# A change to a kernel

A Trainium2 kernel in raw Bass. Each change is traced through the code before it is run; then its result is given, and at the end why.

## The inputs

From the reference program:

~~~python
D_MODEL = 1024
BATCH = 1
SEQ = 256
DEPTH = 1
NORM_EPS = 1e-5
GLA_HEADS = 4
GLA_DK = 128
GLA_DV = 256
GLA_GATE_RANK = 16
GLA_TAU = 16.0
GLA_CHUNK = 64
SWA_Q_HEADS = 16
SWA_KV_HEADS = 2
SWA_GROUP = SWA_Q_HEADS // SWA_KV_HEADS
SWA_HEAD_DIM = 64
SWA_WINDOW = 128
ROPE_THETA = 10000.0
N_EXPERTS = 32
TOP_K = 4
D_FF = D_MODEL
SWIGLU_LIMIT = 7.0
SWIGLU_ALPHA = 1.702
MOE_BLOCK = 256
SPLIT_SIZES = (
    GLA_HEADS * GLA_DK,
    GLA_HEADS * GLA_DK,
    GLA_HEADS * GLA_DV,
    GLA_HEADS * GLA_DV,
    GLA_GATE_RANK,
    SWA_Q_HEADS * SWA_HEAD_DIM,
    SWA_KV_HEADS * SWA_HEAD_DIM,
    SWA_KV_HEADS * SWA_HEAD_DIM,
    D_MODEL,
    D_MODEL,
)
D_IN = sum(SPLIT_SIZES)
kernel_name = "hybrid_gla_swa_sink_moe"
_drawn_inputs = setup_inputs
def setup_inputs(seed: int = 0) -> dict:
    key = jax.random.key(seed)
    ks = jax.random.split(key, 20)
    f32 = jnp.float32
    L = DEPTH
    def nrm(k, shape, scale):
        return jax.random.normal(k, shape, f32) * scale
    return {
        "x": nrm(ks[0], (BATCH, SEQ, D_MODEL), 1.0),
        "g_mix": 1.0 + nrm(ks[1], (L, D_MODEL), 0.02),
        "w_in": nrm(ks[2], (L, D_MODEL, D_IN), D_MODEL ** -0.5),
        "b_in": nrm(ks[3], (L, D_IN), 0.02),
        "w_gla_gate": nrm(ks[4], (L, GLA_GATE_RANK, GLA_HEADS * GLA_DK), GLA_GATE_RANK ** -0.5),
        "b_gla_gate": nrm(ks[5], (L, GLA_HEADS * GLA_DK), 0.5),
        "g_gla_head": 1.0 + nrm(ks[6], (L, GLA_DV), 0.02),
        "w_gla_out": nrm(ks[7], (L, GLA_HEADS * GLA_DV, D_MODEL), (GLA_HEADS * GLA_DV) ** -0.5),
        "sinks": nrm(ks[8], (L, SWA_Q_HEADS), 1.0),
        "w_swa_out": nrm(ks[9], (L, SWA_Q_HEADS * SWA_HEAD_DIM, D_MODEL), (SWA_Q_HEADS * SWA_HEAD_DIM) ** -0.5),
        "w_out": nrm(ks[10], (L, D_MODEL, D_MODEL), D_MODEL ** -0.5),
        "g_ffn": 1.0 + nrm(ks[11], (L, D_MODEL), 0.02),
        "w_router": nrm(ks[12], (L, D_MODEL, N_EXPERTS), D_MODEL ** -0.5),
        "b_router": nrm(ks[13], (L, N_EXPERTS), 0.01),
        "w_e1": nrm(ks[14], (L, N_EXPERTS, D_MODEL, 2 * D_FF), D_MODEL ** -0.5),
        "b_e1": nrm(ks[15], (L, N_EXPERTS, 2 * D_FF), 0.01),
        "w_e2": nrm(ks[16], (L, N_EXPERTS, D_FF, D_MODEL), D_FF ** -0.5),
        "b_e2": nrm(ks[17], (L, N_EXPERTS, D_MODEL), 0.01),
        "g_final": 1.0 + nrm(ks[18], (D_MODEL,), 0.02),
    }
def setup_inputs(seed=0):
    import zlib
    import numpy as np
    out = dict(_drawn_inputs(seed))
    spreads = {}
    factors = {'g_gla_head': 3.36, 'sinks': 3.502, 'b_e1': 8.0, 'b_e2': 8.0, 'g_final': 2.907}
    for name, (base, spread) in spreads.items():
        noise = np.random.default_rng([zlib.crc32(name.encode()), seed]).standard_normal(out[name].shape)
        drawn = base * np.exp(spread * noise) if base else spread * noise
        out[name] = __import__('jax').numpy.asarray(drawn.astype(out[name].dtype))
    for name, factor in factors.items():
        out[name] = (out[name] * factor).astype(out[name].dtype)
    return out
~~~

## The kernel

This version passes the check below. Parts that the changes do not touch are left out, as marked.

~~~python
from contextlib import ExitStack
import numpy as np
import concourse.bass as bass
from concourse import mybir
ALU = mybir.AluOpType
ACT = mybir.ActivationFunctionType
F32 = mybir.dt.float32
F32R = mybir.dt.float32r
BF16 = mybir.dt.bfloat16
U32 = mybir.dt.uint32
I32 = mybir.dt.int32
AX_X = mybir.AxisListType.X
P = 128
D = 1024
SEQ = 256
# ... lines 16 to 23 left out
QH, HD = 16, 64
# ... lines 25 to 30 left out
NE = 32
# ... lines 32 to 37 left out
BW = 512
NSLOT = 16
SLOTW = 2048
# ... lines 41 to 44 left out
CHW = 2 * SLOTW
NCHUNK = NSLOT // 2
CH1, CH2 = 4, 2
CH = CH1 + CH2
UNROLL = 4
# ... lines 50 to 52 left out
PLACE = [6, 7, 4, 5, 0, 1, 2, 3, 8, 9, 10, 11]
HELD = len(PLACE)
EARLY = [c for c in range(HELD) if RING0 // 2 <= PLACE[c] < NCHUNK]
MIDDLE = sorted((c for c in range(HELD) if PLACE[c] < RING0 // 2), key=PLACE.__getitem__)
# ... lines 57 to 59 left out
def place(n):
    return PLACE[n % HELD]
# ... lines 62 to 87 left out
def tables():
    t = np.zeros((P, NTAB), np.float32)
    p = np.arange(P)[:, None]
    t[:, T_ID:T_ID + P] = np.eye(P)
    s = np.arange(SEQ)[None, :]
    t[:, T_SWA:T_SWA + SEQ] = np.where((s > p) & (s <= p + P), 0.0, NEG)
    t[:, T_DIAG:T_DIAG + 32] = np.arange(32)[None, :] >= p % 32
    inv = np.float32(10000.0) ** (-np.arange(HALF, dtype=np.float32) / np.float32(HALF))
    for i in range(TT):
        ang = (np.arange(P, dtype=np.float32) + np.float32(P * i))[:, None] * inv[None, :]
        t[:, T_COS + i * HALF:T_COS + (i + 1) * HALF] = np.cos(ang)
        t[:, T_SIN + i * HALF:T_SIN + (i + 1) * HALF] = np.sin(ang)
    t[:, T_TRI:T_TRI + P] = p < np.arange(P)[None, :]
    t[:, T_ONE:T_ONE + P] = 1.0
    t[:, T_IOTA:T_IOTA + SLOTS] = np.arange(SLOTS)[None, :]
    t[:, T_THR:T_THR + PASSES] = np.arange(PASSES)[None, :] * SLOTS
    t[:, T_THR] = -1.0
    t[:, T_HOT:T_HOT + NE] = np.arange(NE)[None, :] == p % NE
    return t
def program(nc, x, wblk, wskv, wgate, cv, rows, brow, tab, wrout, be1, be2, gfin, wexp, out):
    with ExitStack() as ctx:
# ... lines 109 to 120 left out
        ring = sb("ring", [P, NSLOT * SLOTW])
        EXT = sb("EXT", [P, (HELD - NCHUNK) * CHW])
        EXT0, EXT1, EXT2 = (EXT[:, n * CHW:(n + 1) * CHW] for n in range(3))
        HT = EXT0[:, 0:SLOTW].rearrange("p (k t) -> p k t", k=KT)
        GV = EXT0[:, SLOTW:CHW].rearrange("p (i d) -> p i d", i=TT)
        GR = EXT1[:, 0:SLOTW].rearrange("p (i d) -> p i d", i=TT)
        X = EXT1[:, SLOTW:CHW].rearrange("p (i d) -> p i d", i=TT)
        SQ = EXT2[:, 0:SLOTW].rearrange("p (i d) -> p i d", i=TT)
        SQR = EXT2[:, SLOTW:CHW].rearrange("p (i d) -> p i d", i=TT)
# ... lines 130 to 147 left out
        def in_tail(n):
            tail[0] += n
            assert tail[0] <= NSLOT * SLOTW
            return ring[:, tail[0] - n:tail[0]]
# ... lines 152 to 187 left out
        def slot(s, rounded=False):
            return slots_R[s][:] if rounded else ring[:, s * SLOTW:(s + 1) * SLOTW]
# ... lines 190 to 210 left out
        END0, END1 = (ring[:, PLACE[c] * CHW:(PLACE[c] + 1) * CHW] for c in range(2))
# ... lines 212 to 222 left out
        XT = XTf.rearrange("p (k c) -> p k c", k=KT)
        REST = [XTf, Y]
        KVf = KVRAW.rearrange("p i d -> p (i d)")
        KDf = KD.rearrange("p i d -> p (i d)")
        MIX = [SIG[:, 0:BW], SIG[:, BW:D], KVf, KDf]
        GB = [PTf[:, 0:BW], PTf[:, BW:D], PTf[:, D:D + BW], KTf]
        PS = ctx.enter_context(nc.psum_tensor("PS", [P, 8, 512], F32))
        def bk(b, w=512, p=P):
            return PS[0:p, b, 0:w]
        x_in, ident_in, tab_in, cv_in, row_in = sem("x_in"), sem("ident_in"), sem("tab_in"), sem("cv_in"), sem("row_in")
        be_in, gfin_in = sem("be_in"), sem("gfin_in")
        unit_in = [sem(f"unit_in{q}") for q in range(len(W_SLOTS))]
        hi_ready = sem("hi_ready")
        lo_v, lo_p = sem("lo_v"), sem("lo_p")
        first_used = sem("first_used")
        bias_in = [sem(f"bias_in{q}") for q in range(2)]
        pj_full = [sem(f"pj_full{b}") for b in range(NPJ)]
        pj_free = [sem(f"pj_free{b}") for b in range(NPJ)]
        ssq0, var0, sd0 = sem("ssq0"), sem("var0"), sem("sd0")
        diag_ready, rsr_full, xt_full, ht_raw, ht_hi, ht_ready = (
            sem("diag_ready"), sem("rsr_full"), sem("xt_full"), sem("ht_raw"), sem("ht_hi"), sem("ht_ready"))
        lr_full, lr_ready, z_full, z_ready = sem("lr_full"), sem("lr_ready"), sem("z_full"), sem("z_ready")
        qrot_ready, qt_full, qt_ready = sem("qrot_ready"), sem("qt_full"), sem("qt_ready")
        krot_ready, kt_full, kt_ready = sem("krot_ready"), sem("kt_full"), sem("kt_ready")
        gate_neg, gate_sp, decay_in, decay_out = sem("gate_neg"), sem("gate_sp"), sem("decay_in"), sem("decay_out")
        gla_ops, gla_sc, gla_pt, gla_o, gla_sq, gla_var, gla_sd, gla_oa = (
            sem("gla_ops"), sem("gla_sc"), sem("gla_pt"), sem("gla_o"), sem("gla_sq"), sem("gla_var"), sem("gla_sd"), sem("gla_oa"))
        gla_zero = sem("gla_zero")
        gr_sig, gr_ready, gr_last = sem("gr_sig"), sem("gr_ready"), sem("gr_last")
        oat_full, oat_hi, oat_lo = sem("oat_full"), sem("oat_hi"), sem("oat_lo")
        obt_hi, obt_lo = sem("obt_hi"), sem("obt_lo")
        sw_s, sw_masked, sw_max, sw_exp = sem("sw_s"), sem("sw_masked"), sem("sw_max"), sem("sw_exp")
        sw_t, sw_ptA, sw_ptV, sw_o = sem("sw_t"), sem("sw_ptA"), sem("sw_ptV"), sem("sw_o")
        sw_rd, sw_p = sem("sw_rd"), sem("sw_p")
        x_in1 = sem("x_in1")
        rsf, xg_ready, out_a = sem("rsf"), sem("xg_ready"), sem("out_a")
        gr_half, be2_ready, tri_ready = sem("gr_half"), sem("be2_ready"), sem("tri_ready")
        rsb_full, xs_ready = sem("rsb_full"), sem("xs_ready")
        mix_ready, mix_hi, mix_lo = sem("mix_ready"), sem("mix_hi"), sem("mix_lo")
        ssq1, var1, sd1, xnT_full, xnT_ready, lgp_full, lgp_ready, lg_full = (
            sem("ssq1"), sem("var1"), sem("sd1"), sem("xnT_full"), sem("xnT_ready"), sem("lgp_full"), sem("lgp_ready"),
            sem("lg_full"))
        top_ready, eg_ready, mask_ready, rank_full, gat_ready, gatT_full, gatT_ready, np_ready = (
            sem("top_ready"), sem("eg_ready"), sem("mask_ready"), sem("rank_full"), sem("gat_ready"), sem("gatT_full"), sem("gatT_ready"), sem("np_ready"))
        slot_in = [sem(f"slot_in{s}") for s in range(HELD)]
        half_in = sem("half_in")
        c3_in, c4_in = sem("c3_in"), sem("c4_in")
        half_used = sem("half_used")
        resid_done, cnt_read = sem("resid_done"), sem("cnt_read")
        chunk_used = sem("chunk_used")
        sel_ready, xg_full, xt_ready = sem("sel_ready"), sem("xg_full"), sem("xt_ready")
        u_read, glu_ready, sgm_ready, act_ready = sem("u_read"), sem("glu_ready"), sem("sgm_ready"), sem("act_ready")
        y_ready, at_full, at_ready = sem("y_ready"), sem("at_full"), [sem(f"at_ready{h}") for h in range(2)]
        selg_ready, selT_full, selT_a, selT_b = sem("selg_ready"), sem("selT_full"), sem("selT_a"), sem("selT_b")
        sele_ready, be1_ready = sem("sele_ready"), sem("be1_ready")
        xp1, rest1, xp2, xp3 = sem("xp1"), sem("rest1"), sem("xp2"), sem("xp3")
        moe_done, xf_ready, ssqf, varf, sdf, out_ready, out_done = (
            sem("moe_done"), sem("xf_ready"), sem("ssqf"), sem("varf"), sem("sdf"), sem("out_ready"), sem("out_done"))
        scattered = sem("scattered")
        qt_cp, selg_raw, lin_ready = sem("qt_cp"), sem("selg_raw"), sem("lin_ready")
        dve_step, act_step = sem("dve_step"), sem("act_step")
        block = ctx.enter_context(nc.Block())
        def w_slot(u):
            return (u - (NU - len(W_SLOTS))) % len(W_SLOTS)
        def w_unit(u, rounded=False):
            return slot(W_SLOTS[w_slot(u)], rounded)[:, 0:unit_width(u)]
        def h_unit(u, rounded=False):
            return slot(H_SLOTS[(u - (NU - len(H_SLOTS))) % len(H_SLOTS)], rounded)[:, 0:unit_width(u)]
        def unit_width(u):
            return KH * (SKVW if BLOCKS[u // 2] == "skv" else BW)
        def split_done(eng, u):
            eng.wait_ge(lo_v, u + 1)
            if u == 0:
                eng.wait_ge(lo_p, 1)
        def landed(eng, u):
            fills = sum(w_slot(n) == w_slot(u) for n in range(u + 1))
            eng.wait_ge(unit_in[w_slot(u)], 16 * fills)
        def slot_of(c):
            s = place(c)
            if s < NCHUNK:
# ... lines 303 to 315 stand in the diff
            else:
                eng.wait_ge(pj_full[u % NPJ], u // NPJ + 1)
        def evacuated(eng, u):
            eng.wait_ge(pj_free[u % NPJ], u // NPJ + 1)
        @block.sync
        def _(sp):
            for i in range(TT):
                sp.dma_start(X[:, i, :], x[i * P:(i + 1) * P, :]).then_inc((x_in, x_in1)[i], 16)
            def bias(n):
                sp.dma_start(BRW[:, n % 2, :], brow[n:n + 1, :].partition_broadcast(P)).then_inc(bias_in[n % 2], 16)
            def first_chunk(c):
                s, dst = slot_of(c)
                if c == 0:
                    sp.wait_ge(gla_o, GH)
                    sp.wait_ge(sw_o, NGRP)
                if c == C_SQ:
                    multiplied(sp, 2 * BLOCKS.index("swao1") + 1)
                elif c in MIDDLE:
                    for n in (2 * s, 2 * s + 1):
                        if n in W_SLOTS:
                            multiplied(sp, NU - len(W_SLOTS) + W_SLOTS.index(n))
                        elif n in H_SLOTS:
                            multiplied(sp, NU - len(H_SLOTS) + H_SLOTS.index(n))
                sp.dma_start(dst, chunk_in(c)).then_inc(slot_in[s], 16)
                if c % CH == CH - 1:
                    sp.sem_inc(half_in, 16)
            early = 0
            for u in range(NU):
                if u >= len(W_SLOTS):
                    multiplied(sp, u - len(W_SLOTS))
                if BLOCKS[u // 2] == "skv":
                    sp.dma_start(w_unit(u), wskv[u % 2]).then_inc(unit_in[w_slot(u)], 16)
                else:
                    sp.dma_start(w_unit(u), wblk[u - 2 * (u >= 6)]).then_inc(unit_in[w_slot(u)], 16)
                if u == 0:
                    sp.dma_start(TAB[:, T_SWA:NTAB], tab[:, T_SWA:NTAB]).then_inc(tab_in, 16)
                if u in (1, 2):
                    bias(u - 1)
                if u == 6:
                    sp.dma_start(WG[0:RANK, :], wgate).then_inc(row_in, 16)
                    sp.dma_start(ROW[:], rows.partition_broadcast(P)).then_inc(row_in, 16)
                    sp.dma_start(WR[:], wrout).then_inc(row_in, 16)
                if u == FREE_AT:
                    first_chunk(C_FREE)
                if u == GATES_DONE + 4:
                    multiplied(sp, GATES_DONE - 1)
                    sp.dma_start(BE1R, be1).then_inc(be_in, 16)
                    sp.dma_start(BE2R, be2.rearrange("e (g w) -> e g w", g=2)).then_inc(be_in, 16)
                for n in range(2, len(BIAS_ROWS)):
                    last = BLOCKS.index(BIAS_ROWS[n - 2])
                    if u == 2 * last + 7:
                        evacuated(sp, 2 * last)
                        evacuated(sp, 2 * last + 1)
                        bias(n)
                if u >= GATES_DONE + 2 and (u - GATES_DONE) % 2 == 0 and early < len(EARLY):
                    first_chunk(EARLY[early])
                    early += 1
            assert early == len(EARLY)
            def load(c, turn=0):
                s, dst = slot_of(c)
                n = turn * (UNROLL * CH) + c
                sp.wait_ge(chunk_used, n - HELD + 1)
                if n >= NE * CH - 3:
                    half = CHW // 2
                    rest_in = (c3_in, c4_in, half_in)[n - NE * CH + 3]
                    sp.dma_start(dst[:, 0:half], chunk_in(n)[:, 0:half]).then_inc(slot_in[s], 16)
                    sp.dma_start(dst[:, half:CHW], chunk_in(n)[:, half:CHW]).then_inc(rest_in, 16)
                    return
                sp.dma_start(dst, chunk_in(n)).then_inc(slot_in[s], 16)
                if c % (UNROLL * CH) == UNROLL * CH - 3:
                    sp.sem_inc(c3_in, 16)
                elif c % (UNROLL * CH) == UNROLL * CH - 2:
# ... lines 388 to 397 stand in the diff
                elif c == UNROLL * CH - 2:
# ... lines 399 to 407 stand in the diff
            first_chunk(C_HT)
            sp.wait_ge(resid_done, 1)
            sp.wait_ge(ssq1, 2 * TT)
            sp.wait_ge(xp3, 2 * TT)
            first_chunk(C_X)
            def refill_by_half(n):
                s, dst = slot_of(n + HELD)
                src = chunk_in(n + HELD)
                half = CHW // 2
                sp.wait_ge(half_used, n + 1)
                sp.dma_start(dst[:, 0:half], src[:, 0:half]).then_inc(slot_in[s], 16)
                sp.wait_ge(chunk_used, n + 1)
                sp.dma_start(dst[:, half:CHW], src[:, half:CHW]).then_inc(slot_in[s], 16)
            for n in range(BY_HALF):
                refill_by_half(n)
# ... lines 423 to 434 stand in the diff
            passes = sp.value_load(NBI[0:1, 0:1], min_val=1, max_val=PASSES)
            with sp.If(passes > 1):
                sp.wait_ge(c3_in, 16 * (NE // UNROLL))
                sp.wait_ge(c4_in, 16 * (NE // UNROLL))
# ... lines 439 to 445 stand in the diff
                sp.wait_ge(out_ready, i + 1)
                sp.dma_start(out[i * P:(i + 1) * P, BW:D], OUTB[:, i, BW:D]).then_inc(out_done, 16)
                if i == 0:
                    sp.wait_ge(out_a, 1)
                    sp.dma_start(out[0:P, 0:BW], OUTB[:, 0, 0:BW]).then_inc(out_done, 16)
            sp.wait_ge(out_done, 2 * 16 * TT)
        @block.gpsimd
        def _(pool):
            nc.gpsimd.memset(PTG[:], 0.0).then_inc(gla_zero, 1)
            pool.wait_ge(hi_ready, 1)
            half = unit_width(0) // 2
            nc.gpsimd.tensor_tensor(w_unit(0, True)[:, half:2 * half], w_unit(0)[:, half:2 * half],
                                    h_unit(0, True)[:, half:2 * half].bitcast(F32), ALU.subtract).then_inc(lo_p, 1)
            pool.wait_ge(row_in, 48)
            def gr_finish(u):
                n, m = (u - 14) // 2, u % 2
                part = GR[:, m, n * BW:(n + 1) * BW]
                pool.wait_ge(gr_sig, u - 13)
                nc.gpsimd.tensor_tensor(part, part, SIG[:, m * BW:(m + 1) * BW], ALU.mult).then_inc(gr_half, 1)
                pool.wait_ge(gr_half, u - 13)
                pv = part.rearrange("p (h d) -> p h d", h=2)
                nc.gpsimd.tensor_tensor(pv, pv, ROW[:, R_HEAD:R_HEAD + GDV].unsqueeze(1).broadcast_to([P, 2, GDV]),
                                        ALU.mult).then_inc(gr_ready, 1)
            def swa_scale(n):
                q, ns = n % 2, (n // (NGRP // TT) + 1) * P
                pool.wait_ge(sw_rd, n + 1)
                nc.gpsimd.tensor_tensor(SS[:, q, :, 0:ns], SS[:, q, :, 0:ns],
                                        S_RD[q].unsqueeze(2).broadcast_to([P, HG, ns]), ALU.mult).then_inc(sw_p, 1)
            for u in range(NU):
                if 10 <= u < 10 + NGRP:
                    swa_scale(u - 10)
                if u in (15, 16, 17):
                    gr_finish(u - 1)
                if u == 18:
                    pool.wait_ge(tab_in, 16)
                    nc.gpsimd.tensor_copy(TRIB[:, 0, :], TAB[:, T_TRI:T_TRI + P]).then_inc(tri_ready, 1)
                    nc.gpsimd.memset(TRIB[:, 1, :], 1.0).then_inc(tri_ready, 1)
            for q in range(2 * TT):
                x_part = X[:, q % 2, q // 2 * BW:(q // 2 + 1) * BW]
                hi, mid, lo = (xp[:, q % 2, q // 2 * BW:(q // 2 + 1) * BW] for xp in XP)
                left = REST[q % 2]
                pool.wait_ge(xp1, q + 1)
                nc.gpsimd.tensor_tensor(left, x_part, hi, ALU.subtract).then_inc(rest1, 1)
                pool.wait_ge(xp2, q + 1)
                nc.gpsimd.tensor_tensor(lo, left, mid, ALU.subtract).then_inc(xp3, 1)
        @block.tensor
        def _(pe):
            mm = nc.tensor.matmul
            pe.wait_ge(ident_in, 16)
            pe.wait_ge(x_in, 16)
            pe.wait_ge(x_in1, 16)
            for a in range(4):
                for q in range(4):
                    k, i = 2 * a + q // 2, q % 2
                    last = nc.tensor.transpose(PS[:, 4 + a, q * P:(q + 1) * P], X[:, i, k * P:(k + 1) * P], ident)
                last.then_inc(xt_full, 1)
                if a == 1:
                    pe.wait_ge(diag_ready, TT)
                    for i in range(TT):
                        last = mm(PS[:, 3, i * P:(i + 1) * P], TAB[:, T_ONE:T_ONE + P], DIAG[:, i * P:(i + 1) * P],
                                  start=True, stop=True)
                    last.then_inc(rsr_full, 1)
            usage = [0]
            def pj_bank():
                b, n = usage[0] % NPJ, usage[0] // NPJ
                usage[0] += 1
                if n:
                    pe.wait_ge(pj_free[b], n)
                return b
            def dense(i, hooks={}):
                name = BLOCKS[i]
                token = name in TOKEN_MAJOR
                src = {"gl": OA2, "sw": OB2, "wo": MIX2}.get(name[:2], HT2)
                w = width = SKVW if name == "skv" else BW
                banks = []
                for kh in range(2):
                    u = 2 * i + kh
                    split_done(pe, u)
                    ws = (h_unit(u, True), w_unit(u, True))
                    if name[:2] == "wo":
                        pe.wait_ge(mix_lo, 2 * (kh + 1))
                    def chain(dst, left, right):
                        for k in range(KH):
                            for a, b in ((0, 0), (1, 0), (0, 1)):
                                last = mm(dst, left(k, a), right(k, b), start=(kh == 0 and k == 0 and a + b == 0 and first),
# ... lines 531 to 604 left out
            def scores(n):
# ... lines 606 to 613 left out
                for hh in range(HG):
                    h = HG * g4 + hh
                    p0 = (h % 2) * HD
                    last = mm(PS[:, 4 + hh % 2, (hh // 2) * SEQ:(hh // 2) * SEQ + ns],
                              qT[p0:p0 + HD, h // 2, i * P:(i + 1) * P],
                              KTT[p0:p0 + HD, h // (QH // 2), 0:ns], start=True, stop=True)
# ... lines 620 to 659 left out
            def gla_scores():
# ... lines 661 to 663 left out
                for h in range(GH):
                    w0, w1, w2 = (w[:, h * SEQ:(h + 1) * SEQ] for w in (W0, W1, W2))
                    gq, gk = GQT[:, h * SEQ:(h + 1) * SEQ], GKT[:, h * SEQ:(h + 1) * SEQ]
                    mm(PS[:, 4 + h, 0:P], w0[:, 0:P], w0[:, P:SEQ], start=True, stop=True)
                    for i in range(TT):
                        c = P + i * P
                        t0 = i * P
                        mm(PS[0:64, 4 + h, c:c + 64], w1[:, t0:t0 + 64], w1[:, t0 + 64:t0 + 128], start=True, stop=True)
                        for q in range(2):
                            s0 = t0 + 64 * q
                            mm(PS[64 * q:64 * q + 32, 4 + h, c + 64:c + 96], w2[:, s0:s0 + 32], w2[:, s0 + 32:s0 + 64],
# ... lines 675 to 785 left out
            HALVED = [place(n) for n in range(BY_HALF)]
            def chunk(turn, n):
                s, data = slot_of(n)
                per_turn = UNROLL * CH // HELD
                halves = 1 if s in HALVED and not (turn is FIRST and n < HELD) else 0
                pe.wait_ge(slot_in[s], 16 * (turn * per_turn + n // HELD + 1 + halves))
                return data
            def final_chunk(turns, n):
                s, data = slot_of(n)
                per_turn = UNROLL * CH // HELD
                assert n // HELD + 1 == per_turn
                pe.wait_ge(slot_in[s], 16 * per_turn * turns + 16 * (s in HALVED))
# ... lines 798 to 807 left out
            def expert_start(turn, j):
                e = turn * UNROLL + j
# ... lines 810 to 812 left out
                if not (turn is FIRST and j == 0):
# ... lines 814 to 816 left out
                if turn is FIRST and j == 0:
                    pe.wait_ge(xt_ready, 1)
                early = turn is FIRST and j == 0
                last = first_product(chunk(turn, j * CH + 0), 0, early=early)
# ... lines 821 to 823 left out
                last.then_inc(chunk_used, 1)
                scatter(0)
                first_product(chunk(turn, j * CH + 1), 1, early=early).then_inc(chunk_used, 1)
                scatter(1).then_inc(scattered, 1)
                first_product(chunk(turn, j * CH + 2), 2, early=early).then_inc(chunk_used, 1)
# ... lines 829 to 834 left out
            def expert_end(done, weights, successor=True, halves=None, early=False):
# ... lines 836 to 839 left out
                first_product(w, 3, (lambda: pe.wait_ge(c3_in, halves)) if halves is not None else None, early).then_inc(chunk_used, 1)
# ... lines 841 to 847 left out
                if halves is not None:
                    pe.wait_ge(c4_in, halves)
                second(w, range(2, 4)).then_inc(chunk_used, 1)
# ... lines 851 to 859 left out
                pe.wait_ge(half_in, 16 * done)
                second(w, range(6, FT)).then_inc(chunk_used, 1)
            def turn_of(turn):
                for j in range(UNROLL):
                    expert_start(turn, j)
                    if j < UNROLL - 1:
                        expert_end(turn * UNROLL + j + 1, lambda c: chunk(turn, j * CH + c), early=turn is FIRST and j == 0)
            def end_of_turn(turns, successor=True):
                expert_end(turns * UNROLL, lambda c: final_chunk(turns, (UNROLL - 1) * CH + c), successor, 16 * turns)
# ... lines 869 to 871 left out
            with pe.Fori(1, passes * (NE // UNROLL)) as turn:
                end_of_turn(turn)
                turn_of(turn)
            end_of_turn(passes * (NE // UNROLL), successor=False)
# ... lines 876 to 882 left out
        def _(act):
# ... lines 884 to 918 left out
            def feature_major(i, dst, c, func):
                for half in range(2):
                    u = 2 * i + half
                    act.wait_ge(pj_full[u % NPJ], u // NPJ + 1)
                    for f in range(2):
                        n = 2 * half + f
                        last = fn(dst[half][:, f * SEQ:(f + 1) * SEQ], PS[:, u % NPJ, f * SEQ:(f + 1) * SEQ], func,
# ... lines 926 to 996 left out
            def high_t(dst, full, done):
                for a in range(4):
                    act.wait_ge(full, a + 1)
                    fn(dst[:, 2 * a:2 * a + 2, :], PS[:, 4 + a, :].rearrange("p (k t) -> p k t", k=2), ACT.Copy).then_inc(done, 1)
# ... lines 1001 to 1060 left out
            with act.Fori(0, passes) as b:
                with act.Fori(0, NE) as e:
# ... lines 1063 to 1096 left out
        def _(dve):
# ... lines 1098 to 1136 left out
            def bias_part(part, dst, raw, base, done):
                places = [dst[(base + n) % 3 * NE:((base + n) % 3 + 1) * NE] for n in range(3)]
# ... lines 1139 to 1150 left out
            def token_major(u, dst, w, done=None):
# ... lines 1152 to 1155 left out
                last = v.tensor_tensor(dst, bk(u % NPJ, w), BRW[:, n % 2, 0:w], ALU.add)
# ... lines 1157 to 1161 left out
            def rotate(src, dst, n, i, done):
# ... lines 1163 to 1168 left out
                for d in dst:
# ... lines 1170 to 1173 left out
                for d in dst:
# ... lines 1175 to 1296 left out
            for n in range(NGRP + 2):
                u = 10 + n
                evac = u % 2 == 1 and u < 18
                if evac:
                    dst, c = (GV, (u - 10) // 2 * BW) if u < 14 else (GR, (u - 14) // 2 * BW)
                    token_major(u - 1, dst[:, 0, c:c + BW], BW)
# ... lines 1303 to 1306 left out
                if evac:
                    token_major(u, dst[:, 1, c:c + BW], BW)
# ... lines 1309 to 1489 left out
            with dve.Fori(0, passes) as b:
                with dve.Fori(0, NE) as e:
                    done = b * NE + e
                    dve.wait_ge(chunk_used, done * CH + 1)
# ... lines 1494 to 1497 left out
                    v.tensor_tensor(SELG, SELG, spread2(GT_[:, :, bass.ds(e, 1)]), ALU.mult).then_inc(selg_ready, 1)
                    for h in range(2):
                        n = done * 2 + h + 1
                        dve.wait_ge(chunk_used, done * CH + 2 * (h + 1))
                        dve.wait_ge(act_ready, n)
                        v.tensor_scalar(GLU, PS[:, 4 + h, 0:AH], LIMIT, None, ALU.min).then_inc(glu_ready, 1)
                        v.tensor_scalar(LIN, PS[:, 4 + h, AH:BW], -LIMIT, LIMIT, ALU.max, ALU.min).then_inc(u_read, 1)
                        dve.wait_ge(glu_ready, n)
                        dve.wait_ge(u_read, n)
                        v.scalar_tensor_tensor(LIN, LIN, 1.0, GLU, ALU.add, ALU.mult).then_inc(lin_ready, 1)
                        dve.wait_ge(lin_ready, n)
                        dve.wait_ge(sgm_ready, n)
                        v.tensor_tensor(LIN, LIN, SGM[h], ALU.mult).then_inc(act_ready, 1)
                        if h == 0:
                            dve.wait_ge(selT_full, done + 1)
                            dve.wait_ge(scattered, done + 1)
                            dve.wait_ge(at_ready[0], done + 1)
                            v.tensor_copy(SELT[SLOTS:P, :], PS[SLOTS:P, 4, AH:AH + SEQ]).then_inc(selT_b, 1)
                    dve.wait_ge(xg_full, done + 2)
                    v.tensor_tensor(XT, x_bank, spread(gffn.unsqueeze(2)), ALU.mult).then_inc(xs_ready, 1)
                    dve.wait_ge(xs_ready, done + 2)
                    dve.wait_ge(rsb_full, done + 2)
                    v.tensor_tensor(XT, scale_bank(4), XT, ALU.mult).then_inc(xt_ready, 1)
                    dve.wait_ge(chunk_used, done * CH + CH)
                    v.tensor_copy(Y, bk(6)).then_inc(y_ready, 1)
            dve.wait_ge(gfin_in, 16)
            for i in range(TT):
                dve.wait_ge(moe_done, i + 1)
                for n in range(2):
                    dve.wait_ge(ssqf, 2 * i + max(n, i) + 1)
                    if n == 1 - i:
                        link(v.tensor_tensor(S_SS[:, i:i + 1], S_SQ[:, 2 * i:2 * i + 1], S_SQ[:, 2 * i + 1:2 * i + 2], ALU.add))
                        v.tensor_scalar(S_VAR[:, i:i + 1], S_SS[:, i:i + 1], 1.0 / D, EPS, ALU.mult, ALU.add).then_inc(varf, 1)
                    v.tensor_tensor(XG[:, i, n * BW:(n + 1) * BW], bk(2 * i + n), GF[:, n * BW:(n + 1) * BW],
                                    ALU.mult).then_inc(xg_ready, 1)
                dve.wait_ge(sdf, i + 1)
                v.reciprocal(S_RS[:, i:i + 1], S_SD[:, i:i + 1]).then_inc(rsf, 1)
                dve.wait_ge(rsf, i + 1)
                dve.wait_ge(xg_ready, 2 * i + 2)
                v.tensor_scalar(OUTB[:, i, BW:D], XG[:, i, BW:D], S_RS[:, i:i + 1], None, ALU.mult).then_inc(out_ready, 1)
def kernel(**inputs):
    import concourse.bacc as bacc
    from concourse.bass_utils import run_bass_kernel_spmd
    f = {k: np.asarray(a) for k, a in inputs.items()}
    x = f["x"].reshape(SEQ, D)
    w_in, b_in = f["w_in"][0], f["b_in"][0]
    at = {}
    off = 0
    for name, size in (("gq", 512), ("gk", 512), ("gv", 1024), ("gr", 1024), ("lr", 16), ("sq", 1024),
                       ("sk", 128), ("sv", 128), ("ga", 1024), ("gb", 1024)):
        at[name] = off
        off += size
    def units(w):
        return w.reshape(2, KH, P, -1).transpose(0, 2, 1, 3).reshape(2, P, -1)
    def columns(name):
        if name[:2] in ("gl", "sw", "wo"):
            w = f[{"gl": "w_gla_out", "sw": "w_swa_out", "wo": "w_out"}[name[:2]]][0]
            n = int(name[-1]) * BW
            return w[:, n:n + BW]
        n = at[name[:2]] + (int(name[2]) * BW if len(name) > 2 else 0)
        return w_in[:, n:n + BW]
    def feature_columns(a):
        return a.reshape(-1, P).T
    s0 = at["sk"]
    lr0 = at["lr"]
    cv = np.zeros((P, NCV), np.float32)
    for c, a in ((C_GMIX, f["g_mix"][0]), (C_BQ, b_in[at["gq"]:at["gq"] + 512]), (C_BK, b_in[at["gk"]:at["gk"] + 512]),
                 (C_BGA, b_in[at["ga"]:at["ga"] + D]), (C_BGB, b_in[at["gb"]:at["gb"] + D]),
                 (C_BGATE, f["b_gla_gate"][0]), (C_GFFN, f["g_ffn"][0])):
        cv[:, c:c + a.size // P] = feature_columns(a)
    cv[:, C_EPS] = EPS
    brow = np.zeros((len(BIAS_ROWS), BW), np.float32)
    for n, name in enumerate(BIAS_ROWS):
        if name == "skv":
            brow[n, 0:KVW] = b_in[s0:s0 + KVW]
            brow[n, KVW:SKVW] = b_in[lr0:lr0 + RANK]
        else:
            c = at[name[:2]] + int(name[2]) * BW
            brow[n] = b_in[c:c + BW]
    sinks = f["sinks"][0].reshape(QH // HG, 2, 2).transpose(0, 2, 1).reshape(-1)
# ... lines 1578 to 1583 stand in the diff
        "wskv": units(np.concatenate([w_in[:, s0:s0 + KVW], w_in[:, lr0:lr0 + RANK]], axis=1)),
        "wgate": f["w_gla_gate"][0],
        "cv": cv,
        "rows": rows,
        "brow": brow,
        "tab": tables(),
        "wrout": f["w_router"][0].reshape(KT, P, NE).transpose(1, 0, 2),
# ... lines 1591 to 1597 stand in the diff
    args = [nc.dram_tensor(k, a.shape, F32, kind="ExternalInput").ap() for k, a in arrays.items()]
    out = nc.dram_tensor("out", (SEQ, D), F32, kind="ExternalOutput").ap()
    program(nc, *args, out)
    res = run_bass_kernel_spmd(nc, [arrays], core_ids=[0])
    return res.results[0]["out"].reshape(1, SEQ, D)
~~~

## The check

Each version is built for the chip and then run in the instruction-level simulator with its race detector on. The run must end, and the outputs must be finite and agree with the reference within bounds. A version can fail by a data race, a semaphore race, a deadlock, NaN or inf, wrong values, a read of memory that it has not written, or a refusal by the build. The simulator fills memory that was never written with NaN and refuses most reads of bytes that still belong to an earlier tile.

## Change 1, to the kernel above

~~~diff
--- before.py
+++ after.py
@@ -303,13 +303,21 @@
                 return s, ring[:, s * CHW:(s + 1) * CHW]
             return s, EXT[:, (s - NCHUNK) * CHW:(s - NCHUNK + 1) * CHW]
         def chunk_in(c):
-            return wexp[c // 2, :, (c % 2) * CHW:(c % 2 + 1) * CHW]
+            n = place(c) % 4
+            return wexp[c // 4, :, n * CHW:(n + 1) * CHW]
         def pair_of(c):
             s, t = place(c), place(c + 1)
             assert t == s + 1
             if s < NCHUNK:
                 return s, t, ring[:, s * CHW:(s + 2) * CHW]
             return s, t, EXT[:, (s - NCHUNK) * CHW:(s - NCHUNK + 2) * CHW]
+        def four_of(c):
+            four = sorted(place(n) for n in range(c, c + 4))
+            s = four[0]
+            assert c % 4 == 0 and s % 4 == 0 and four[3] == s + 3
+            if s < NCHUNK:
+                return four, ring[:, s * CHW:(s + 4) * CHW]
+            return four, EXT[:, (s - NCHUNK) * CHW:(s - NCHUNK + 4) * CHW]
         def multiplied(eng, u):
             if u % 2 == 0:
                 eng.wait_ge(first_used, u // 2 + 1)
@@ -388,10 +396,11 @@
                     sp.sem_inc(c4_in, 16)
                 if c % CH == CH - 1:
                     sp.sem_inc(half_in, 16)
-            def load_pair(turn, p0, c):
+            def load_pair(turn, q0, c):
                 even, odd, dst = pair_of(c)
+                n = place(c) % 4
                 sp.wait_ge(chunk_used, turn * (UNROLL * CH) + c + 1 - HELD + 1)
-                sp.dma_start(dst, wexp[p0 + c // 2]).then_inc(slot_in[even], 16)
+                sp.dma_start(dst, wexp[q0 + c // 4, :, n * CHW:(n + 2) * CHW]).then_inc(slot_in[even], 16)
                 sp.sem_inc(slot_in[odd], 16)
                 if c == UNROLL * CH - 4:
                     sp.sem_inc(c3_in, 16)
@@ -399,9 +408,21 @@
                     sp.sem_inc(c4_in, 16)
                 if c % CH == CH - 2:
                     sp.sem_inc(half_in, 16)
-            def load_body(turn, p0):
-                for c in range(0, UNROLL * CH, 2):
-                    load_pair(turn, p0, c)
+            def load_four(turn, q0, c):
+                four, dst = four_of(c)
+                sp.wait_ge(chunk_used, turn * (UNROLL * CH) + c + 3 - HELD + 1)
+                sp.dma_start(dst, wexp[q0 + c // 4]).then_inc(slot_in[four[0]], 16)
+                for s in four[1:]:
+                    sp.sem_inc(slot_in[s], 16)
+                if c == UNROLL * CH - 4:
+                    sp.sem_inc(c3_in, 16)
+                    sp.sem_inc(c4_in, 16)
+                for n in range(c, c + 4):
+                    if n % CH == CH - 1:
+                        sp.sem_inc(half_in, 16)
+            def load_body(turn, q0):
+                for c in range(0, UNROLL * CH, 4):
+                    load_four(turn, q0, c)
             for c in MIDDLE:
                 first_chunk(c)
             sp.wait_ge(lgp_full, 1)
@@ -423,12 +444,17 @@
             for n in range(HELD + BY_HALF, 2 * UNROLL * CH - HELD):
                 load(n)
             for c in range(HELD, 2 * HELD, 2):
-                load_pair(1, UNROLL * CH // 2, c)
+                load_pair(1, UNROLL * CH // 4, c)
             last = NE // UNROLL - 1
-            with sp.Fori(2, last) as i:
-                load_body(i, i * (UNROLL * CH // 2))
-            for c in range(0, UNROLL * CH - CH, 2):
-                load_pair(last, last * (UNROLL * CH // 2), c)
+            for c in range(0, HELD, 2):
+                load_pair(2, 2 * (UNROLL * CH // 4), c)
+            for c in range(HELD, UNROLL * CH, 4):
+                load_four(2, 2 * (UNROLL * CH // 4), c)
+            with sp.Fori(3, last - 1) as i:
+                load_body(i, i * (UNROLL * CH // 4))
+            for turn in (last - 1, last):
+                for c in range(0, UNROLL * CH - CH * (turn == last), 2):
+                    load_pair(turn, turn * (UNROLL * CH // 4), c)
             for c in range(UNROLL * CH - CH, UNROLL * CH):
                 load(c, last)
             sp.wait_ge(np_ready, 1)
@@ -439,7 +465,7 @@
                 sp.wait_ge(half_in, 16 * NE)
                 with sp.Fori(1, passes) as b:
                     with sp.Fori(0, NE // UNROLL) as i:
-                        load_body(b * (NE // UNROLL) + i, i * (UNROLL * CH // 2))
+                        load_body(b * (NE // UNROLL) + i, i * (UNROLL * CH // 4))
             sp.wait_ge(y_ready, passes * NE)
             sp.dma_start(GF, gfin.partition_broadcast(P)).then_inc(gfin_in, 16)
             for i in range(TT):
@@ -1578,6 +1604,8 @@
     rows = np.concatenate([sinks, f["g_gla_head"][0], f["b_router"][0]])[None, :]
     w1 = f["w_e1"][0].reshape(NE, 2, 4, P, 2, 2, AH, 2).transpose(0, 5, 1, 3, 2, 4, 7, 6).reshape(NE, CH1, P, CHW)
     w2 = f["w_e2"][0].reshape(NE, FT, P, D)[:, F_ORDER].reshape(NE, CH2, 4, P, D).transpose(0, 1, 3, 2, 4).reshape(NE, CH2, P, CHW)
+    wexp = np.concatenate([w1, w2], axis=1).reshape(NE * CH // HELD, HELD, P, CHW)[:, np.argsort([4 * (c // 4) + PLACE[c] % 4 for c in range(HELD)])]
+    wexp = wexp.reshape(NE * CH // 4, 4, P, CHW).transpose(0, 2, 1, 3).reshape(-1, P, 4 * CHW)
     arrays = {
         "x": x,
         "wblk": np.concatenate([units(columns(n)) for n in BLOCKS if n != "skv"]),
@@ -1591,7 +1619,7 @@
         "be1": f["b_e1"][0].reshape(NE, 2, 2, AH, 2).transpose(0, 2, 1, 4, 3).reshape(NE, 2 * D),
         "be2": f["b_e2"][0],
         "gfin": f["g_final"][None, :],
-        "wexp": np.concatenate([w1, w2], axis=1).reshape(NE * CH // 2, 2, P, CHW).transpose(0, 2, 1, 3).reshape(-1, P, 2 * CHW),
+        "wexp": wexp,
     }
     arrays = {k: np.ascontiguousarray(a) for k, a in arrays.items()}
     nc = bacc.Bacc("TRN2", target_bir_lowering=False, num_devices=1, dynamic_dma_scratch_size=1024)
~~~

### Trace

1. The hunks, in the diff's order.
 - `chunk_in`: indexes `wexp[c // 4, :, n * CHW:...]` with `n = place(c) % 4`.
 - `four_of`: new; returns four sorted slots and one view of 4*CHW columns in `ring` or `EXT`.
 - `load_pair`: same destination and semaphores; source is now half of a group of four.
 - `load_four`: new; one DMA, its completion increment on `slot_in[four[0]]`, and `sem_inc` on the other three slots; also touches `c3_in`, `c4_in`, `half_in`.
 - `load_body`: steps by four.
 - Schedule: turn 2 is peeled into pairs and fours, turns 3 to 5 run in `sp.Fori(3, last - 1)`, and turns 6 and 7 are pairs plus single loads.
 - Later passes: `load_body` with the new group stride.
 - Host: `wexp` is permuted and regrouped by four.

2. Does the host layout match `chunk_in`? `PLACE` is [6,7,4,5,0,1,2,3,8,9,10,11]. The sort keys for c = 0..11 are 2,3,0,1,4,5,6,7,8,9,10,11, and `argsort` gives [2,3,0,1,4,...,11]. Position 0 of a group holds chunk 2 and position 2 holds chunk 0. `chunk_in(0)` takes n = 6 % 4 = 2, so it finds chunk 0. `chunk_in(4)` takes group 1, n = 0, which is chunk 4. The shape is 192/12 = 16 blocks of 12, regrouped to 48 groups, [48, 128, 4*CHW]. The last chunk is 191: group 47, place(191) = 11, n = 3, in bounds. The layout agrees.

3. Pair sources. For c = 0, 2, 4, 6, 8, 10 the value n is 2, 0, 0, 2, 0, 2, so `n:n+2` stays inside the group. Turn 1 with c = 12 reads group 6 + 3 = 9, which holds chunks 36..39, and 24 + 12 = 36 is right. Turn 7 with c = 16 reads group 42 + 4 = 46, whose first chunk is 184 = 168 + 16. These agree.

4. Four destinations. c = 0 and c = 12 give slots [4,5,6,7], c = 4 gives [0,1,2,3], and c = 8 gives [8,9,10,11] in `EXT`, which is exactly (12 - 8)*CHW wide. The asserts hold. Each partition receives 4*4096*4 = 65536 bytes. The Trainium skill's warning about rows concerns ones longer than 64 KiB with an awkward element count; this row is exactly 64 KiB and divides freely. Data position `place % 4` equals the offset of the slot in the view, so values would land correctly.

5. Coverage of turns. Turn 2: pairs c = 0..10, fours c = 12, 16, 20. `Fori(3, 6)`: turns 3, 4, 5 with fours at 0..20. Turn 6: pairs through 22. Turn 7: pairs through 16, then `load(c, last)` for 18..23. No chunk is skipped or repeated.

6. Can a four overwrite a slot still in use? `sp.wait_ge(chunk_used, turn * (UNROLL * CH) + c + 3 - HELD + 1)`: for turn 2, c = 12, the threshold is 48 + 15 - 12 + 1 = 52. The four covers chunks 60..63, whose predecessors are 48..51. PE increments `chunk_used` once per chunk, in order, so 52 means all four are done. The write-after-read side is ordered. Does the wider wait starve PE? With chunk 51 used, chunks 52..59 may already have been issued, so there is no cycle.

7. Do the semaphore totals agree? Each slot of a four gains 16, once per fill. `c3_in` and `c4_in` gain 16 at c = 20, once per turn. `half_in` rises for n = 5, 11, 17, 23 through the inner loop, once per expert. The counts match the PE thresholds.

8. When does each increment occur, though? In `load_four`, `sp.dma_start(dst, wexp[q0 + c // 4]).then_inc(slot_in[four[0]], 16)` increments at landing. `for s in four[1:]: sp.sem_inc(slot_in[s], 16)` is executed by SP right after issue, without waiting for data. The Trainium skill's DMA page states that only the full completion increment shows that the data has landed. The scheme is safe only where PE waits on `four[0]` before it waits on the other three.

9. In `load_pair` that condition holds: the completion goes to `place(c)`, the slot of the chunk consumed first. For the four at c = 4, chunk 4 is in slot 0 = `four[0]`. For c = 8, chunk 8 is in slot 8 = `four[0]`. Both are safe.

10. For c = 12, `sorted` gives `four[0]` = 4, but PE consumes chunk 12 first, in place(12) = 6, then chunk 13 in slot 7, and only then chunk 14 in slot 4. Turn 2, j = 2 calls `chunk(turn, 12)`, which waits on `slot_in[6]` for 16*(2*2 + 1 + 1 + halves). The preceding fills, including turn 2's pair at c = 0, supply one 16 less; the missing 16 comes from `sp.sem_inc(slot_in[6], 16)`. The wait therefore passes while the 8 MiB transfer may still be writing slots 4..7. `first_product` then reads columns of slot 6 that the DMA writes.

11. Does another printed wait cover it? `chunk_used` is a wait on SP, before issue. `xt_ready` and the activation semaphores concern other buffers. `slot_in[4]` is waited on only for chunk 14, two products later. `half_in` in the preceding expert needs 16*done, and belongs to an earlier chunk. Lines 810 to 816 are left out, but nothing printed suggests a wait on this DMA there. Slot 7 is equally exposed. The same occurs at c = 0 and c = 12 of turns 3 to 5, and in later passes if taken.

12. Is it a semaphore race instead? Slot 6's previous DMA increment was observed by PE before chunk 48 was used, and SP waited for `chunk_used` 52 before issuing, so the `sem_inc` is ordered after it. Only this increment can meet the threshold. The count is unambiguous; it simply does not carry the landing.

13. Layout, bounds, totals and slot reuse close. The fault is a completion signal placed on slot 4 while the first reader looks at slot 6. The missing order holds on every schedule from turn 2's c = 12 onward. The forecast is a data race between the four-chunk DMA and the PE's read of `ring` slot 6; stale weights would be a consequence behind it.

Verdict before the run: it fails with a data race (chance of passing: 4 in 100).

### Result

The version failed with a data race.

~~~text
RaceCondition: Single-core race (core 0)
READ(ring) without proper synchronization with prior op WRITE(ring) that updates slot_in4 to 112, but this READ only waited on slot_in4 >= 96. The prior op is SDMA packets on HWDGE queue of SP (qSPDynamicHW) engines 0,1,2,3,4,5,6,7,8,9,10,11,12,13,14,15 (#105 on engine 0).
Prior Instruction I-284 :  SP DMACopy wait:S[chunk_used]>=52 out=[dt.float32@ring_set+16384:[[32768, 128], [1, 16384]]] in=[dt.float32@wexp_set+31457280:[[16384, 128], [1, 16384]]] queue=qSPDynamicHW mode=Copy oob_is_err=True cce_op=AluOpType.bypass single_packet=False ant_dge_precooked=True  update:S[slot_in4]+=16
Current Instruction I-3472 :  PE Matmult wait:S[slot_in6]>=R[PE_tmp_3469] out=[dt.float32@PS_set+2048:[[4096, 64], [1, 512]]] in=[dt.float32@ring_set+24576:[[32768, 128], [1, 512]], dt.float32@MX_set+3072:[[4096, 128], [1, 64]]] start_tensor_calc=False stop_tensor_calc=False tile_size=(128, 64) tile_position=(0, 0) 
~~~

## Trying a fix

Step 10 found it. The prior write, I-284 behind `chunk_used` 52, lifts `slot_in4` to 112; the PE had waited on that semaphore only to 96. I-3472 waits on `slot_in6` and reads at 24576, slot 6. The completion belongs on `place(c)`, with immediate increments on the other three.

~~~diff
--- before.py
+++ after.py
@@ -412,6 +412,6 @@
                 four, dst = four_of(c)
                 sp.wait_ge(chunk_used, turn * (UNROLL * CH) + c + 3 - HELD + 1)
-                sp.dma_start(dst, wexp[q0 + c // 4]).then_inc(slot_in[four[0]], 16)
-                for s in four[1:]:
+                sp.dma_start(dst, wexp[q0 + c // 4]).then_inc(slot_in[place(c)], 16)
+                for s in [s for s in four if s != place(c)]:
                     sp.sem_inc(slot_in[s], 16)
                 if c == UNROLL * CH - 4:
~~~

The PE consumes chunk `c` of each four first, so its wait on slot 6, 0 or 8 now carries the landing of all four. Each slot still gains 16 per fill, and `half_in`, `c3_in` and `c4_in` are waited on later than that chunk. The next increment of each slot follows `chunk_used`. The remaining risk is a fault in left-out PE lines, or at the handover between fours and pairs, that the first race hid; it looks small. Chance of passing: 90 in 100.

The patched version passed the check.

The run confirms that the completion on `slot_in[place(c)]` closes the reported race, and that no further fault stood behind it in the check; the patched version was not run on a chip. The patch cures the fault. It adds no wait and keeps every four-chunk DMA, so nothing of the change is given up. That `half_in`, `c3_in` and `c4_in` are waited on later rests partly on left-out PE lines.

## Why change 1 failed

The rule is from the Trainium skill's DMA page: only the full completion increment shows that the data has landed. Before the change, `load_pair` and `load` kept to it: a pair's completion went to the slot of the chunk multiplied first, and only the second slot had a plain increment. By that page a chip is exposed too and could multiply the slot's old weights (not run).

The trace in hindsight. The forecast was right. Step 10 decided it, on the condition that steps 8 and 9 gave; those three hold. Lines 810 to 816, which step 11 had to leave open, are settled by the message: no wait there orders this read after the copy. It also settles the `halves` term: 112 on `slot_in4` is six fills plus one half. The exposure of slot 7, and of c = 0 in turns 3 to 5, follows from the same lines but was not reported by the run; the patched version removes both.

To carry over. When several loads are merged into one DMA that completes on one slot's semaphore and the other slots get plain increments, check that the consumer waits for the full completion count before its first read of any of the merged data. Where it waits slot by slot, putting the completion on the slot it waits on first does this; with a permuted placement that need not be the lowest slot.
